# A change to a kernel

A Trainium2 kernel in raw Bass. Each change is traced through the code before it is run; then its result is given, and at the end why.

## The inputs

From the reference program:

~~~python
D_MODEL = 1024
BATCH = 1
SEQ = 256
DEPTH = 2
HEAD_DIM = 64
A_HEADS = D_MODEL // (4 * HEAD_DIM)
A_VDIM = 2 * HEAD_DIM
B_HEADS = D_MODEL // (2 * HEAD_DIM)
C_HEADS = D_MODEL // HEAD_DIM
Q_BLOCK = 128
N_GROUPS = 4
EXPERTS_PER_GROUP = 4
N_EXPERTS = N_GROUPS * EXPERTS_PER_GROUP
TOP_K = 2
D_EXPERT = D_MODEL
MOE_BLOCK = 128
EPS = 1e-6
N_EVEN = (DEPTH + 1) // 2
N_ODD = DEPTH // 2
kernel_name = 'hybrid_diff_stickbreak_fox_hmoe'
_drawn_inputs = setup_inputs
def setup_inputs(seed: int = 0) -> dict:
    key = jax.random.key(seed)
    ks = iter(jax.random.split(key, 32))
    nrm = lambda shape, scale: jax.random.normal(next(ks), shape, jnp.float32) * scale
    gain = lambda shape: 1.0 + nrm(shape, 0.02)
    d = D_MODEL
    return {
        'x': nrm((BATCH, SEQ, d), 1.0),
        'norm_mix_g': gain((DEPTH, d)),
        'norm_ffn_g': gain((DEPTH, d)),
        'ab_w_in': nrm((N_EVEN, d, 3 * d), d ** -0.5),
        'a_q_gain': gain((N_EVEN, HEAD_DIM)),
        'a_k_gain': gain((N_EVEN, HEAD_DIM)),
        'a_lam_q1': nrm((N_EVEN, HEAD_DIM), 0.1),
        'a_lam_k1': nrm((N_EVEN, HEAD_DIM), 0.1),
        'a_lam_q2': nrm((N_EVEN, HEAD_DIM), 0.1),
        'a_lam_k2': nrm((N_EVEN, HEAD_DIM), 0.1),
        'a_subln_g': gain((N_EVEN, A_VDIM)),
        'ab_w_out': nrm((N_EVEN, d, d), d ** -0.5),
        'c_w_in': nrm((N_ODD, d, 3 * d + C_HEADS), d ** -0.5),
        'c_b_f': jax.random.uniform(next(ks), (N_ODD, C_HEADS), jnp.float32, 2.0, 5.0),
        'c_q_gain': gain((N_ODD, HEAD_DIM)),
        'c_k_gain': gain((N_ODD, HEAD_DIM)),
        'c_w_out': nrm((N_ODD, d, d), d ** -0.5),
        'moe_w_group': nrm((DEPTH, d, N_GROUPS), d ** -0.5),
        'moe_b_group': nrm((DEPTH, N_GROUPS), 0.01),
        'moe_w_router': nrm((DEPTH, d, N_EXPERTS), d ** -0.5),
        'moe_b_router': nrm((DEPTH, N_EXPERTS), 0.01),
        'moe_w_gate': nrm((DEPTH, N_EXPERTS, d, D_EXPERT), d ** -0.5),
        'moe_w_up': nrm((DEPTH, N_EXPERTS, d, D_EXPERT), d ** -0.5),
        'moe_w_down': nrm((DEPTH, N_EXPERTS, D_EXPERT, d), D_EXPERT ** -0.5),
    }
def setup_inputs(seed=0):
    import zlib
    import numpy as np
    out = dict(_drawn_inputs(seed))
    spreads = {}
    factors = {'a_lam_k2': 3.506,
     'c_q_gain': 8.0,
     'c_k_gain': 5.213,
     'moe_b_group': 4.358,
     'moe_b_router': 5.781}
    for name, (base, spread) in spreads.items():
        noise = np.random.default_rng([zlib.crc32(name.encode()), seed]).standard_normal(out[name].shape)
        drawn = base * np.exp(spread * noise) if base else spread * noise
        out[name] = __import__('jax').numpy.asarray(drawn.astype(out[name].dtype))
    for name, factor in factors.items():
        out[name] = (out[name] * factor).astype(out[name].dtype)
    return out
~~~

## The kernel

This version passes the check below. Parts that the changes do not touch are left out, as marked.

~~~python
import math
from contextlib import ExitStack
import concourse.bass as bass
from concourse import mybir
F32 = mybir.dt.float32
F32R = mybir.dt.float32r
BF16 = mybir.dt.bfloat16
I32 = mybir.dt.int32
ALU = mybir.AluOpType
ACT = mybir.ActivationFunctionType
AX_X = mybir.AxisListType.X
P = 128
D = 1024
T = 256
# ... lines 15 to 18 left out
COLS = 512
UNITS = 6
UNIT = SUB * D
HD = 64
A_HEADS, B_HEADS, C_HEADS = 4, 8, 16
JOBS = 8
N_GROUPS, PER_GROUP = 4, 4
N_EXPERTS = N_GROUPS * PER_GROUP
# ... lines 27 to 30 left out
QUAD = 4
# ... lines 32 to 37 left out
SLOTS = 64
ROUNDS = T // SLOTS
EPS = 1e-6
NEG = -1e30
SW = 3 * P
LAYERS = 2
LAM_INIT = 0.8 - 0.6 * math.exp(-0.3 * 0)
STEPS = 2 * UNITS
SCALE = HD ** -0.5
ROOTS_EVEN = 5
# ... lines 48 to 55 stand in the diff
            return ctx.enter_context(nc.semaphore(f"{name}_{layer}"))
        self.rsq_in = shared["rsq_in"]
        self.rsq_guess = shared["rsq_guess"]
        self.hn_ready = shared["hn_ready"]
        self.w_high = shared["w_high"]
        self.w_low = shared["w_low"]
        self.out_psum = shared["out_psum"]
        self.x_mixed = shared["x_mixed"]
        self.ht_psum = shared["ht_psum"]
        self.ht_ready = shared["ht_ready"]
        self.proj_psum = shared["proj_psum"]
        self.proj_out = shared["proj_out"]
# ... lines 68 to 71 left out
        self.squared = sem("squared")
        self.sumsq_psum = sem("sumsq_psum")
        self.root_done = sem("root_done")
# ... lines 75 to 111 left out
def trunk(nc, x, norm_mix_g, norm_ffn_g, ab_w_in, a_q_gain, a_k_gain, a_lam_q1, a_lam_k1, a_lam_q2,
          a_lam_k2, a_subln_g, ab_w_out, c_w_in, c_b_f, c_q_gain, c_k_gain, c_w_out, moe_w_group,
          moe_b_group, moe_w_router, moe_b_router, moe_w_gate, moe_w_up, moe_w_down, out):
    with ExitStack() as ctx:
# ... lines 116 to 151 left out
        squares = [pT_flat[:, COLS * i:COLS * (i + 1)] for i in range(2)]
# ... lines 153 to 171 left out
        slide = sb("slide", [P, 126])
# ... lines 173 to 181 left out
        lam_in = probs_flat[:, SW:SW + 4 * HD].rearrange("p (a b) -> p a b", a=4)
        lam_prod = probs_flat[:, SW + 4 * HD:SW + 6 * HD].rearrange("p (a b) -> p a b", a=2)
        lam_s = sb("lam_s", [P, 4])
# ... lines 185 to 192 left out
        root_y = sb("root_y", [P, T])
        root_t = root_ln
# ... lines 195 to 198 left out
        root_parts = probs_flat[0:96, 5 * T:5 * T + T // 2].bitcast(BF16)
# ... lines 200 to 218 left out
        take = root_y[:, P:P + NT * SLOTS].rearrange("p (t s) -> p t s", t=NT)
# ... lines 220 to 222 left out
        bank = [ctx.enter_context(nc.psum_tensor(f"bank{i}", [P, COLS], F32)) for i in range(8)]
        ACC, GATE, UP, Y, MISC = bank[0:4], bank[4], bank[5], bank[6], bank[7]
        O_BANK, SUM_BANK = bank[6], bank[7]
# ... lines 226 to 238 left out
        lam_sums = sem("lam_sums")
        lam_exp = sem("lam_exp")
# ... lines 241 to 253 left out
        shared = {name: sem(name) for name in (
            "rsq_in", "rsq_guess", "hn_ready", "w_high", "w_low",
            "out_psum", "x_mixed", "ht_psum", "ht_ready",
            "proj_psum", "proj_out", "o_psum", "o_ready", "scores_psum", "exp_done")}
# ... lines 258 to 265 left out
        norm_steps = [sum(2 for k, _ in units if k == "norm") for units in PLAN]
        SUBLN, SUB_AT = 4, JOBS - 2
        def is_b(layer, job):
            return layer == 0 and job >= A_HEADS
        def score_banks(layer, j):
            first = (2, 4, 0)[(j - A_HEADS) % 3] if is_b(layer, j) else 2 + 2 * (j % 2)
            return bank[first:first + 2]
# ... lines 273 to 282 left out
        def expert_rhs(u, s, half):
            return ring[u][:, s * D + HALF * half:s * D + HALF * (half + 1)]
        def maps_before(layer, job):
            return job + max(0, job - A_HEADS) if layer == 0 else 2 * job
        def roots_before(layer, which):
            names = ("mix", "qk") + (("sub",) if layer == 0 else ()) + ("ffn0", "ffn1")
            return names.index(which) + 1 + ROOTS_EVEN * layer
        def place(k, u):
            return PLACES[UNITS * k + u]
        def turns(quad, k):
            return quad * QUAD + k
        def used(s, quad, k, u):
            slot, lap = place(k, u)
# ... lines 296 to 302 stand in the diff
            return normed[:, t, HALF * h:HALF * (h + 1)].rearrange("p (q s) -> p s q", s=SUB)[:, s, :]
        def gains(table, layer, h, n):
            g = table[:, layer, SUB * h:SUB * (h + 1)]
            return g.rearrange("p (c a) -> p c a", a=1).to_broadcast([P, SUB, n])
        def on_diagonal(maps):
            return maps[:, 0:SW].rearrange("p (b k) -> p b k", b=3)[:, 0:3:2, :]
        def map_cols(i):
            return slice(0, P) if i == 0 else slice(P, SW)
        block = ctx.enter_context(nc.Block())
        @block.sync
        def _(sp):
# ... lines 314 to 339 left out
            for i, (q, k) in enumerate(((a_q_gain, a_k_gain), (c_q_gain, c_k_gain))):
                for j, g in enumerate((q, k)):
                    for m in range(2):
                        load(g_qk[HD * m:HD * (m + 1), i, j:j + 1],
# ... lines 344 to 364 left out
            for layer in range(LAYERS):
                s = layers[layer]
                for u in range(UNITS):
                    sp.wait_ge(s.proj_psum, STEPS * layer + 2 * u + 2)
# ... lines 369 to 371 left out
                sp.wait_ge(s.scores_psum, 2 * JOBS * (layer + 1))
                load_unit(layer, OVER_QK, OVER_QK - UNITS, 1)
                sp.wait_ge(s.o_ready, JOBS * layer + JOBS)
# ... lines 375 to 384 left out
                with sp.Fori(0, last_quad) as quad:
                    first = (quad & (N_EXPERTS // QUAD - 1)) * QUAD
                    next_first = ((quad + 1) & (N_EXPERTS // QUAD - 1)) * QUAD
                    for i in [*range(RING + 1, QUAD_UNITS), *range(RING + 1)]:
# ... lines 389 to 395 left out
                        load_unit(layer, slot, u, (first if i > RING else next_first) + k)
# ... lines 397 to 411 left out
        def _(pool):
            steps = [0]
            def own(ins):
                steps[0] += 1
                ins.then_inc(pool_step, 1)
                pool.wait_ge(pool_step, steps[0])
# ... lines 418 to 429 left out
            own(pool.memset(slide[:, :], 0.0))
            for g in range(3):
                made(pool.memset(slide[0:HD, 30 + 32 * g:31 + 32 * g], 1.0))
                made(pool.memset(slide[HD:P, 31 + 32 * g:32 + 32 * g], 1.0))
# ... lines 434 to 462 left out
        def _(act):
            act.preload_act_table_set("natural_log_exp_and_others")
            steps = [0]
            def own(ins):
                steps[0] += 1
                ins.then_inc(act_step, 1)
                act.wait_ge(act_step, steps[0])
# ... lines 470 to 472 left out
            def weights_high(layer, u):
                s = layers[layer]
                act.wait_ge(s.unit_loaded[u], WIN)
                if u >= 2:
                    act.wait_ge(s.proj_psum, STEPS * layer + 2 * (u - 1))
                for h in range(2):
                    part = slice(SUB * h, SUB * (h + 1))
                    act.activation(w_high[u % 2][:, part, :], win_view(u)[:, part, :],
                                   ACT.Copy).then_inc(s.w_high, 1)
            def root_guess(s, n, r, c0, c1, scale=1.0):
                act.wait_ge(s.rsq_in, n)
                own(act.activation(root_ln[0:r, c0:c1], root_x[0:r, c0:c1], ACT.Ln, scale=scale))
                act.activation(root_y[0:r, c0:c1], root_ln[0:r, c0:c1], ACT.Exp, scale=-0.5
                               ).then_inc(s.rsq_guess, 1)
            def slots_free(layer, j):
                s = layers[layer]
                if j >= 2 and is_b(layer, j - 2):
                    act.wait_ge(s.o_psum, JOBS * layer + j - 1)
                elif j >= 2:
                    act.wait_ge(s.t_psum, maps_before(layer, j - 1))
            def exponentials(layer, j):
                s = layers[layer]
                banks = score_banks(layer, j)
                if is_b(layer, j):
                    if j >= 2 and is_b(layer, j - 2):
                        act.wait_ge(s.t_psum, maps_before(layer, j - 1))
                    elif j >= 2:
                        act.wait_ge(s.o_psum, JOBS * layer + j - 1)
                    z = pT[:, 2 * (j % 2):2 * (j % 2) + 2, :]
                    for m in range(2):
                        act.wait_ge(s.scores_psum, 2 * JOBS * layer + 2 * j + m + 1)
                        last = act.activation(z[:, m, :], banks[m][:, 0:SW], ACT.Abs)
                    own(last)
                    own(act.activation(z, z, ACT.Exp, scale=-1.0))
                    act.activation(z, z, ACT.Ln, bias=1.0).then_inc(s.b_ln, 1)
                    return
                for m in range(2):
# ... lines 510 to 514 left out
                    for i in range(NT):
                        k = 2 * m + i
                        last = act.activation(probs[:, slot, map_cols(i)], b[:, map_cols(i)], ACT.Exp,
# ... lines 518 to 520 left out
            def second(layer, j):
                s = layers[layer]
                if is_b(layer, j):
                    slots_free(layer, j)
                    for m in range(2):
                        slot = 2 * (j % 2) + m
                        act.wait_ge(s.t_psum, maps_before(layer, j) + m + 1)
                        act.activation(probs[:, slot, :], score_banks(layer, j)[m][:, 0:SW], ACT.Exp
                                       ).then_inc(s.exp_done, 1)
                    return
                act.wait_ge(s.t_psum, maps_before(layer, j) + 1)
                if j >= 2:
                    act.wait_ge(s.o_psum, JOBS * layer + j - 1)
                act.activation(pT[:, 2 * (j % 2), :], bank[0][:, 0:SW], ACT.Copy).then_inc(s.pt_act, 1)
            def output(layer, j):
                s = layers[layer]
                act.wait_ge(s.o_psum, JOBS * layer + j + 1)
                act.activation(oT[:, j, :], O_BANK[:, 0:T], ACT.Copy).then_inc(s.o_ready, 1)
                if layer == 0 and j < A_HEADS:
                    act.wait_ge(s.o_ready, JOBS * layer + j + 1)
                    act.activation(o_squares[:, j, :], oT[:, j, :], ACT.Square
                                   ).then_inc(s.o_squared, 1)
            for layer in range(LAYERS):
# ... lines 544 to 549 left out
                    sum_squares(s, t)
                root_guess(s, roots_before(layer, "mix"), P, 0, NT)
                if not whole(layer, 0):
                    weights_high(layer, 0)
                act.wait_ge(s.ht_psum, 8 * layer + 4)
                act.wait_ge(s.ht_ready, 8 * layer + 4)
                for h in range(2):
                    part = slice(SUB * h, SUB * (h + 1))
                    act.activation(h_high[:, part, :], hT[:, part, :], ACT.Copy
                                   ).then_inc(tokens_high, 1)
# ... lines 560 to 565 stand in the diff
                        act.wait_ge(s.proj_out, STEPS * layer + j + 1)
                        if done >= 2:
                            act.wait_ge(s.sumsq_psum, done - 1)
                        c = first + 2 * (j % 2)
                        act.activation(squares[done % 2],
                                       qkT[:, c:c + 2, :].rearrange("p a b -> p (a b)"), ACT.Square
                                       ).then_inc(s.squared, 1)
                        done += 1
                    if j == 1 and layer == 1:
                        act.wait_ge(s.forget_abs, 1)
# ... lines 576 to 586 stand in the diff
                    if 1 <= i < JOBS + 1:
                        second(layer, i - 1)
                    if i >= 2:
                        output(layer, i - 2)
                    if layer == 0 and i == SUB_AT:
                        root_guess(s, roots_before(layer, "sub"), P, 0, T)
                for t in range(NT):
                    for h in range(2):
                        act.wait_ge(s.x_mixed, 4 * layer + 2 * t + h + 1)
                        act.activation(unread[2 * t + h],
# ... lines 597 to 599 left out
                    root_guess(s, roots_before(layer, f"ffn{t}"), P, t, t + 1, 1.0 / D)
                    if t == 1:
                        act.wait_ge(rt_shift, layer + 1)
                        act.activation(rt[:, 2], rt[:, 1], ACT.Exp).then_inc(rt_exp, 1)
# ... lines 604 to 608 left out
                act.activation(rt[:, 12, :, 1:2], rt[:, 12, :, 0:1], ACT.Exp).then_inc(rt_gap_exp, 1)
# ... lines 610 to 613 left out
                with act.Fori(0, last_quad + 1) as quad:
                    for k in range(QUAD):
                        now, after = turns(quad, k + 1), turns(quad, k + 2)
                        act.wait_ge(*used(s, quad, k, 1))
                        act.activation(sig, GATE[:, :], ACT.Exp, scale=-1.0).then_inc(s.gate_exp, 1)
# ... lines 619 to 622 left out
        def _(dve):
            steps = [0]
            def own(ins):
                steps[0] += 1
                ins.then_inc(dve_step, 1)
                dve.wait_ge(dve_step, steps[0])
            ts, tt, stt = nc.vector.tensor_scalar, nc.vector.tensor_tensor, nc.vector.scalar_tensor_tensor
            def root_in(s, src, r, c0, c1, count):
                ts(root_x[0:r, c0:c1], src, 1.0 / count, EPS, ALU.mult, ALU.add).then_inc(s.rsq_in, 1)
            def root_out(s, n, r, c0, c1):
                xs, ys, tmp = root_x[0:r, c0:c1], root_y[0:r, c0:c1], root_t[0:r, c0:c1]
                dve.wait_ge(s.rsq_guess, n)
                own(stt(tmp, xs, -0.5, ys, ALU.mult, ALU.mult))
                own(tt(tmp, tmp, ys, ALU.mult))
                return stt(ys, tmp, 1.5, ys, ALU.add, ALU.mult)
            def root(s, n, src, r, c0, c1, count):
                root_in(s, src, r, c0, c1, count)
                return root_out(s, n, r, c0, c1)
            def leave_transposed(layer, n, table, groups, first_bank):
                s = layers[layer]
                for g in groups:
                    t, h = g // 2, g % 2
                    dve.wait_ge(s.ht_psum, 8 * layer + 4 * n + g + 1)
                    tt(hT[:, SUB * h:SUB * (h + 1), P * t:P * (t + 1)],
                       bank[first_bank + g][:, :].rearrange("p (c t) -> p c t", c=SUB),
                       gains(table, layer, h, P), ALU.mult).then_inc(s.ht_ready, 1)
            def mix_norm(layer):
                s = layers[layer]
                dve.wait_ge(squares_summed, 3 * NT * layer + NT)
                own(root(s, roots_before(layer, "mix"), ssq[:, 0:NT], P, 0, NT, D))
                for t in range(NT):
                    ts(hn[:, t, :], x_sb[:, t, :], root_y[:, t:t + 1], None, ALU.mult
# ... lines 655 to 659 left out
            def mixed_and_normed(layer):
                s = layers[layer]
                def add(q):
                    dve.wait_ge(s.out_psum, 4 * layer + q + 1)
                    xq = x_sb[:, q // 2, HALF * (q % 2):HALF * (q % 2 + 1)]
                    tt(xq, bank[2 + q][:, :], xq, ALU.add).then_inc(s.x_mixed, 1)
                def norm(t):
                    xs, ys, tmp = root_x[:, t:t + 1], root_y[:, t:t + 1], root_t[:, t:t + 1]
# ... lines 668 to 670 left out
                    dve.wait_ge(s.rsq_guess, roots_before(layer, f"ffn{t}"))
                    own(stt(tmp, xs, -0.5 / D, ys, ALU.mult, ALU.mult))
                    own(tt(tmp, tmp, ys, ALU.mult))
# ... lines 674 to 683 left out
            def make_tables():
                dve.wait_ge(params_loaded, PARAMS)
                dve.wait_ge(consts_made, CONSTS)
                tt(earlier[:, :, :], desc4[:, :].rearrange("p (a j) -> p a j", a=1).to_broadcast(
# ... lines 688 to 692 left out
                for m in range(2):
                    last = tt(lam_prod[:, m, :], lam_in[:, 2 * m, :], lam_in[:, 2 * m + 1, :], ALU.mult)
                own(last)
                nc.vector.tensor_reduce(lam_s[:, 0:2], lam_prod, AX_X, ALU.add).then_inc(lam_sums, 1)
# ... lines 697 to 700 left out
                dve.wait_ge(lam_exp, 1)
                own(tt(neg_lam[:, :], lam_s[:, 3:4], lam_s[:, 2:3], ALU.subtract))
                own(ts(neg_lam[:, :], neg_lam[:, :], -LAM_INIT, None, ALU.add))
            def first(layer, j):
                s = layers[layer]
                if is_b(layer, j):
                    return
                for m in range(2):
                    slot = 2 * (j % 2) + m
                    dve.wait_ge(s.scores_psum, 2 * JOBS * layer + 2 * j + m + 1)
                    for i in range(NT):
                        k = 2 * m + i
                        last = nc.vector.tensor_reduce(nmax[:, j % 2, k:k + 1],
                                                       score_banks(layer, j)[m][:, map_cols(i)],
                                                       AX_X, ALU.max,
                                                       negate=True)
                    last.then_inc(s.max_ready, 1)
            def second(layer, j):
                s = layers[layer]
                slot = 2 * (j % 2)
                if is_b(layer, j):
                    dve.wait_ge(s.b_ln, j - A_HEADS + 1)
                    for m in range(2):
                        z = pT[:, slot + m, :]
                        own(stt(z, score_banks(layer, j)[m][:, 0:SW], 0.0, z, ALU.max, ALU.add))
                        diagonal = z.rearrange("p (b k) -> p b k", b=3)[:, 0:3:2, :]
                        tt(diagonal, diagonal,
                           strict[:, :].rearrange("p (a k) -> p a k", a=1).to_broadcast([P, 2, P]),
                           ALU.mult).then_inc(s.p_ready, 1)
                    return
                dve.wait_ge(s.exp_done, 2 * JOBS * layer + 2 * j + 2)
                own(nc.vector.reciprocal(rinv[:, j % 2, :], rsum[:, j % 2, :]))
                if layer == 0:
                    own(ts(rinv[:, j % 2, 2:4], rinv[:, j % 2, 2:4], neg_lam[:, :], None, ALU.mult))
                    for i in range(NT):
                        p1 = probs[:, slot, map_cols(i)]
                        last = ts(p1, p1, rinv[:, j % 2, i:i + 1], None, ALU.mult)
                    own(last)
                    for i in range(NT):
                        p1, p2 = probs[:, slot, map_cols(i)], probs[:, slot + 1, map_cols(i)]
                        last = stt(p1, p2, rinv[:, j % 2, 2 + i:3 + i], p1, ALU.mult, ALU.add)
                    last.then_inc(s.p_ready, 1)
                    return
                for m in range(2):
                    for i in range(NT):
                        k = 2 * m + i
                        p1 = probs[:, slot + m, map_cols(i)]
                        last = ts(p1, p1, rinv[:, j % 2, k:k + 1], None, ALU.mult)
                    last.then_inc(s.p_ready, 1)
            def third(layer, j):
# ... lines 751 to 754 left out
                if j >= 2:
                    dve.wait_ge(s.o_psum, JOBS * layer + j - 1)
                nc.vector.tensor_copy(pT[:, 2 * (j % 2) + 1, :], bank[1][:, 0:SW]).then_inc(s.pt_dve, 1)
            def tokens_low(layer):
                for h in range(2):
                    part = slice(SUB * h, SUB * (h + 1))
                    dve.wait_ge(tokens_high, 2 * layer + h + 1)
                    tt(h_low[:, part, :], hT[:, part, :], h_high[:, part, :].bitcast(F32),
                       ALU.subtract).then_inc(tokens_low_made, 1)
            def weights_low(layer, u):
                s = layers[layer]
                for h in range(2):
                    part = slice(SUB * h, SUB * (h + 1))
                    dve.wait_ge(s.w_high, 2 * split(layer, u) + h - 1)
                    tt(w_low[u][:, part, :], win_view(u)[:, part, :],
                       w_high[u % 2][:, part, :].bitcast(F32), ALU.subtract).then_inc(s.w_low, 1)
            def forget_gate(s):
# ... lines 772 to 777 left out
                own(stt(lf, z, 0.0, ln1, ALU.min, ALU.subtract))
# ... lines 779 to 781 left out
                own(tt(z, z, cum[0][:, :], ALU.subtract))
                own(nc.vector.tensor_copy(cum[1][:, :], z))
                own(tt(z, z, cum[1][:, :], ALU.subtract))
                own(nc.vector.tensor_copy(cum[2][:, :], z))
                for g in range(3):
                    r = slice(32 * g, 32 * (g + 1))
# ... lines 788 to 791 left out
            def first_of(row_max, values, out_ap):
                own(tt(rt[:, 3], values, spread(row_max, [P, NT, 4]), ALU.is_equal))
                d = desc4[:, :].rearrange("p (a k) -> p a k", a=1).to_broadcast([P, NT, 4])
                own(tt(rt[:, 4], rt[:, 3], d, ALU.mult))
                own(nc.vector.tensor_reduce(rt[:, 5, :, 0:1], rt[:, 4], AX_X, ALU.max))
                own(tt(out_ap, d, spread(rt[:, 5, :, 0:1], [P, NT, 4]), ALU.is_equal))
            def route(layer):
# ... lines 799 to 802 left out
                for t in range(NT):
                    last = stt(lg[:, t, :], MISC[:, NR * t:NR * (t + 1)], root_y[:, t:t + 1],
                               b_rt[:, layer, :], ALU.mult, ALU.add)
                own(last)
                groups = lg[:, :, 0:N_GROUPS]
                experts = lg[:, :, N_GROUPS:NR].rearrange("p t (g e) -> p t g e", g=N_GROUPS)
                own(reduce(rt[:, 0, :, 0:1], groups, AX_X, ALU.max))
                tt(rt[:, 1], groups, spread(rt[:, 0, :, 0:1], [P, NT, 4]), ALU.subtract
                   ).then_inc(rt_shift, 1)
                first_of(rt[:, 0, :, 0:1], groups, rt[:, 6])
                in_group = rt[:, 6].rearrange("p t (g a) -> p t g a", a=1).to_broadcast(
                    [P, NT, N_GROUPS, PER_GROUP])
                for t in range(NT):
                    last = tt(picked[:, t], experts[:, t], in_group[:, t], ALU.mult)
# ... lines 817 to 826 left out
                tt(pairs(0), other, this, ALU.is_gt)
                own(tt(pairs(1), other, this, ALU.is_equal))
                own(tt(pairs(1), pairs(1), before, ALU.mult))
                own(tt(pairs(0), pairs(0), pairs(1), ALU.add))
                own(reduce(rt[:, 8], pairs(0), AX_X, ALU.add))
                own(ts(rt[:, 10], rt[:, 8], 2.0, None, ALU.is_lt))
                for t in range(NT):
                    last = tt(chosen_bf[:, t].rearrange("p (g e) -> p g e", g=N_GROUPS), in_group[:, t],
# ... lines 835 to 854 left out
                own(tt(rt[:, 11], rt[:, 10], rt[:, 9], ALU.subtract))
                own(tt(rt[:, 5], rt[:, 11], rt[:, 7], ALU.mult))
                own(reduce(rt[:, 0, :, 2:3], rt[:, 5], AX_X, ALU.add))
                tt(rt[:, 12, :, 0:1], rt[:, 0, :, 2:3], rt[:, 0, :, 1:2], ALU.subtract
# ... lines 859 to 865 left out
                own(tt(rt[:, 13, :, 3:4], rt[:, 13, :, 2:3], rt[:, 12, :, 1:2], ALU.mult))
                tt(rt[:, 3], rt[:, 9], spread(rt[:, 13, :, 2:3], [P, NT, 4]), ALU.mult)
                own(tt(rt[:, 4], rt[:, 11], spread(rt[:, 13, :, 3:4], [P, NT, 4]), ALU.mult))
                own(tt(rt[:, 3], rt[:, 3], rt[:, 4], ALU.add))
                for t in range(NT):
                    last = tt(weight_of[:, t, 0:N_EXPERTS].rearrange("p (g e) -> p g e", g=N_GROUPS),
# ... lines 872 to 878 left out
            def make_take(layer, n):
                for t in range(NT):
                    last = ts(take[:, t, :], slot_id[:, 0, :],
                              slot_of[:, t, bass.ds(n, 1)], root_y[:, t:t + 1],
# ... lines 883 to 890 left out
            def leave_tokens(layer, n):
                g = gain_ffn[:, layer, :].rearrange("p (h s a) -> p s h a", h=2, a=1)
                dve.wait_ge(layers[layer].xt_psum, n)
                tt(xT, MISC[:, :].rearrange("p (s h t) -> p s h t", s=SUB, h=2),
                   g.to_broadcast([P, SUB, 2, SLOTS]), ALU.mult).then_inc(layers[layer].xt_ready, 1)
            own(nc.vector.memset(wf3[:, :, :], 0.0))
            nc.vector.memset(b_f[:, :], 0.0).then_inc(forget_zeroed, 1)
            nc.vector.memset(slot_of[:, :, ROUNDS * N_EXPERTS:], -1.0).then_inc(forget_zeroed, 1)
            for layer in range(LAYERS):
                s = layers[layer]
                mix_norm(layer)
                if not whole(layer, 0):
                    weights_low(layer, 0)
                    dve.wait_ge(s.forget_psum, 1)
                    tokens_low(layer)
                spreads = norm_steps[layer]
# ... lines 907 to 913 stand in the diff
                        is_k = 1 if 2 * g >= spreads else 0
                        q2 = qkT[:, 2 * g:2 * g + 2, :].rearrange("p a b -> p (a b)")
                        stt(q2, q2, g_qk[:, layer, is_k:is_k + 1], bank[2 + g % 4][:, :],
                            ALU.mult, ALU.mult).then_inc(s.root_applied, 1)
# ... lines 918 to 923 stand in the diff
                    else:
                        c = at + 2 * (j % 2)
                        dst = qkT[:, c:c + 2, :].rearrange("p a b -> p (a b)")
                    if kind == "scaled":
                        ts(dst, bank[j % 2][:, :], SCALE, None, ALU.mult).then_inc(s.proj_out, 1)
                    else:
                        nc.vector.tensor_copy(dst, bank[j % 2][:, :]).then_inc(s.proj_out, 1)
                    if to_split and j == 0:
                        weights_low(layer, to_split)
                    if whole(layer, 0) and j == 1:
                        tokens_low(layer)
# ... lines 935 to 958 stand in the diff
                    if layer == 0 and i == SUB_AT:
                        dve.wait_ge(s.o_sumsq, 1)
                        root_in(s, SUM_BANK[:, 0:T], P, 0, T, P)
                    if layer == 0 and i == SUB_AT + 1:
                        root_out(s, roots_before(layer, "sub"), P, 0, T).then_inc(s.root_done, 1)
                    if layer == 0 and i == SUB_AT + 2:
                        for g in range(2):
                            dve.wait_ge(s.sub_spread, g + 1)
                            o2 = oT[:, 2 * g:2 * g + 2, :].rearrange("p a b -> p (a b)")
# ... lines 968 to 978 left out
                with dve.Fori(0, last_quad + 1) as quad:
                    for k in range(QUAD):
# ... lines 981 to 986 left out
                        tt(sig, GATE[:, :], sig, ALU.mult).then_inc(s.gate_act, 1)
                        dve.wait_ge(s.gate_act, turns(quad, k + 1))
                        dve.wait_ge(*used(s, quad, k, 3))
                        tt(hid, UP[:, :], sig, ALU.mult).then_inc(s.hid_ready, 1)
# ... lines 991 to 1003 left out
        def _(pe):
            mm = nc.tensor.matmul
            def tokens_across(layer, n, groups, first_bank):
                s = layers[layer]
                for g in groups:
# ... lines 1009 to 1017 left out
            def scores(layer, j):
                s = layers[layer]
                banks = score_banks(layer, j)
                if layer == 0:
                    cq, ck = (j, A_HEADS + j) if j < A_HEADS else (4 + j, 8 + j)
                else:
                    cq, ck = j, JOBS + j
                if is_b(layer, j) and j == A_HEADS + 2:
                    pe.wait_ge(s.pt_act, A_HEADS)
                elif is_b(layer, j) and j > A_HEADS + 2:
                    pe.wait_ge(s.exp_done, 2 * JOBS * layer + 2 * (j - 2))
                elif j >= 2:
                    pe.wait_ge(s.exp_done, 2 * JOBS * layer + 2 * (j - 1))
                if is_b(layer, j):
                    for m in range(2):
                        r = slice(HD * m, HD * (m + 1))
                        mm(banks[m][:, 0:T], qkT[r, ck, 0:P], qkT[r, cq, 0:T], start=True,
                           stop=False, skip_group_check=True)
                    for m in range(2):
                        r = slice(HD * m, HD * (m + 1))
                        mm(banks[m][:, T:SW], qkT[r, ck, P:T], qkT[r, cq, P:T], start=False,
                           stop=False, skip_group_check=True).then_inc(s.scores_psum, 1)
                    return
                for m in range(2):
                    if layer == 0:
                        mm(banks[m][:, 0:SW], ident_bf[:, :], bias_a[:, j, :], start=True, stop=False,
                           skip_group_check=True)
                        continue
                    head = sel_head[:, 2 * j + m:2 * j + m + 1]
                    mm(banks[m][:, 0:SW], head.to_broadcast([96, P]), cum_neg[:, :], start=True,
                       stop=False, skip_group_check=True)
                    mm(on_diagonal(banks[m]), ident_bf[:, :], on_diagonal(mask_causal), start=False,
                       stop=False, skip_group_check=True)
                for i in range(NT):
                    for m in range(2):
                        r = slice(HD * m, HD * (m + 1))
                        last = mm(banks[m][:, map_cols(i)], qkT[r, cq, P * i:P * (i + 1)],
                                  qkT[r, ck, 0:P * (i + 1)], start=False, stop=(i == NT - 1),
                                  skip_group_check=True)
                        if i == NT - 1:
                            last.then_inc(s.scores_psum, 1)
            def across(layer, j):
                s = layers[layer]
                n = maps_before(layer, j)
                for m in range(maps_before(layer, j + 1) - n):
                    slot = 2 * (j % 2) + m
                    pe.wait_ge(s.p_ready, n + m + 1)
                    if is_b(layer, j):
                        b, soft = score_banks(layer, j)[m], pT[:, slot, :]
                        mm(b[:, 0:SW], neg_from[:, :], soft, start=False, stop=False,
                           skip_group_check=True)
                        mm(b[:, P:T], neg_ones[:, :], soft[:, T:SW], start=False, stop=False,
                           skip_group_check=True)
                        mm(on_diagonal(b), ident_bf[:, :], on_diagonal(mask_strict), start=False,
                           stop=True, skip_group_check=True).then_inc(s.t_psum, 1)
                        continue
                    if j >= 1:
                        pe.wait_ge(s.pt_dve if m else s.pt_act, j)
                    for k in range(3):
                        last = nc.tensor.transpose(bank[m][:, P * k:P * (k + 1)],
                                                   probs[:, slot, P * k:P * (k + 1)], ident[:, :])
                    last.then_inc(s.t_psum, 1)
            def weighted_values(layer, j):
                s = layers[layer]
                if is_b(layer, j):
                    pe.wait_ge(s.exp_done, 2 * JOBS * layer + 2 * j + 2)
# ... lines 1084 to 1087 left out
                if j >= 1:
                    pe.wait_ge(s.o_ready, JOBS * layer + j)
                source = probs if is_b(layer, j) else pT
                slot = 2 * (j % 2)
                if layer == 0 and j < A_HEADS:
                    heads = [(slice(0, P), P * j, P)]
                else:
                    at = HALF + P * (j - A_HEADS) if layer == 0 else P * j
                    heads = [(slice(HD * m, HD * (m + 1)), at + HD * m, HD) for m in range(2)]
                for k in range(NT):
                    for m, (r, col, n) in enumerate(heads):
                        w = source[:, slot + m, 0:T] if k == 0 else source[:, slot + m, T:SW]
                        last = mm(O_BANK[r, P * k:T], v_sb[:, k, col:col + n], w, start=(k == 0),
                                  stop=(k == NT - 1), skip_group_check=True)
                last.then_inc(s.o_psum, 1)
            def sub_sums(s):
                pe.wait_ge(s.o_squared, SUBLN)
                for j in range(SUBLN):
                    last = mm(SUM_BANK[32 * j:32 * (j + 1), 0:T], slide_all[:, 31:63],
                              o_squares[:, j, :], start=True, stop=True, skip_group_check=True)
                last.then_inc(s.o_sumsq, 1)
            def sub_spread(s):
                pe.wait_ge(s.root_done, 2)
                for g in range(2):
                    for c in range(2):
                        h = 32 * (2 * g + c)
                        last = mm(SUB_BANKS[g][:, T * c:T * (c + 1)],
                                  ident[:, h:h + 1].to_broadcast([P, P]), root_y[:, :],
# ... lines 1116 to 1118 left out
            for layer in range(LAYERS):
# ... lines 1120 to 1124 left out
                if layer == 1:
                    pe.wait_ge(forget_loaded, FORGET)
                    for c in range(NC):
                        last = mm(O_BANK[0:96, 0:T], wf3[:, c, :], hT[:, c, :], start=(c == 0),
                                  stop=(c == NC - 1))
                    last.then_inc(s.forget_psum, 1)
                normed = norm_steps[layer]
                def spread_roots(g0, g1):
                    for g in range(g0, g1):
                        if g >= 4:
                            pe.wait_ge(s.root_applied, g - 3)
                        for c in range(2):
                            for m in range(2):
                                k = 2 * (2 * g + c) + m
                                last = mm(bank[2 + g % 4][HD * m:HD * (m + 1), T * c:T * (c + 1)],
# ... lines 1140 to 1145 stand in the diff
                    else:
                        pe.wait_ge(tables_made, A_HEADS)
                    pe.wait_ge(s.root_applied, normed)
                    scores(layer, 0)
                    scores(layer, 1)
# ... lines 1151 to 1159 stand in the diff
                    products = [(high, h_high), (low, h_high), (high, h_low)]
                    if whole(layer, u):
                        pe.wait_ge(s.unit_loaded[u], WIN)
                        products = [(win_view(u), hT)]
                    else:
                        pe.wait_ge(s.w_high, 2 * split(layer, u))
                        pe.wait_ge(tokens_high, 2 * layer + 2)
                    for n, (w, x_part) in enumerate(products):
                        if n == 1:
# ... lines 1169 to 1176 stand in the diff
                                if kind == "v":
                                    t = j % 2
                                    last = mm(bank[j % 2][:, :], x_part[:, c, P * t:P * (t + 1)],
                                              w[:, c, :], start=(n == 0 and c == 0),
                                              stop=(final and c == NC - 1))
                                    continue
                                col = P * (2 * (j % 2) + half)
                                last = mm(bank[j % 2][:, T * half:T * (half + 1)],
                                          w[:, c, col:col + P], x_part[:, c, :],
# ... lines 1186 to 1208 stand in the diff
                if layer == 0:
                    pe.wait_ge(s.sub_applied, 2)
                pe.wait_ge(wout_loaded, 32 * (layer + 1))
                pe.wait_ge(s.o_ready, JOBS * layer + JOBS)
                pe.wait_ge(s.exp_done, 2 * JOBS * layer + 2 * JOBS)
                for q in range(4):
                    t, h = q // 2, q % 2
                    for c in range(NC):
                        last = mm(bank[2 + q][:, :], oT[:, c, P * t:P * (t + 1)],
# ... lines 1218 to 1225 left out
                for i in range(NT):
                    for h in range(2):
# ... lines 1228 to 1230 left out
                        for c in range(SUB * h, SUB * (h + 1)):
                            last = mm(MISC[:, NR * i:NR * (i + 1)], hT[:, c, P * i:P * (i + 1)],
                                      w_rt[:, layer, c, :], start=(c == 0), stop=(c == NC - 1))
                last.then_inc(logits_psum, 1)
                def residual(q):
                    mm(ACC[q][:, :], ident[:, :], x_sb[:, q // 2, HALF * (q % 2):HALF * (q % 2 + 1)],
# ... lines 1237 to 1243 left out
                for k, terms in ranks:
                    for n, (w, t) in enumerate(terms):
                        last = mm(Y[:, N_EXPERTS * k:N_EXPERTS * (k + 1)], w[:, :], chosen_bf[:, t, :],
                                  start=(n == 0), stop=(n == len(terms) - 1))
                last.then_inc(rank_psum, 1)
                def gather(n):
                    pe.wait_ge(s.take_ready, n)
                    for t in range(NT):
                        for h in range(2):
                            last = mm(MISC[SLOTS * h:SLOTS * (h + 1), :], take[:, t, :],
# ... lines 1254 to 1262 left out
                def two_halves(b, left, quad, turn, units):
                    for h, u in enumerate(units):
# ... lines 1265 to 1267 left out
                        for k in range(SUB):
                            for half in range(2):
                                last = mm(b[SLOTS * half:SLOTS * (half + 1), :], left(h, k),
                                          expert_rhs(slot, k, half), start=(h == 0 and k == 0),
                                          stop=(h == 1 and k == SUB - 1))
                        last.then_inc(s.unit_used[slot], 1)
                def scatter(count, k):
                    pe.wait_ge(s.giveT_ready, count)
                    pe.wait_ge(s.y_out, count)
                    for t in range(NT):
                        for half in range(2):
                            r = slice(SLOTS * half, SLOTS * (half + 1))
                            mm(ACC[2 * t + half][:, :], giveT[k % 2][r, P * t:P * (t + 1)],
# ... lines 1281 to 1336 left out
~~~

## The check

Each version is built for the chip and then run in the instruction-level simulator with its race detector on. The run must end, and the outputs must be finite and agree with the reference within bounds. A version can fail by a data race, a semaphore race, a deadlock, NaN or inf, wrong values, a read of memory that it has not written, or a refusal by the build. The simulator fills memory that was never written with NaN and refuses most reads of bytes that still belong to an earlier tile.

## Change 1, to the kernel above

~~~diff
--- before.py
+++ after.py
@@ -48,8 +48,8 @@
 EVEN_UNITS = [("norm", 0), ("norm", 4), ("v", 0), ("scaled", 8), ("plain", 12), ("v", HALF)]
 ODD_UNITS = [("norm", 0), ("norm", 4), ("norm", 8), ("norm", 12), ("v", 0), ("v", HALF)]
 PLAN = [EVEN_UNITS, ODD_UNITS]
-SPREAD_FROM = (7, 10)
-EARLY_AT = ((STEPS - 1, 0), (STEPS - 1, 2))
+SPREAD_FROM, SPREAD_TO, SPREAD_AT = (7, 9), (11, 11), (0, 2)
+SCORED, ACROSS = 3, (1, 0)
 class LayerSignals:
     def __init__(self, nc, ctx, layer, shared):
         def sem(name):
@@ -296,7 +296,7 @@
             return s.unit_used[slot], quad * USES[slot] + (lap + 1)
         def spread_by(layer, j):
             groups, first = norm_steps[layer], SPREAD_FROM[layer]
-            return min(groups, max(0, -(-groups * (j - first + 1) // (STEPS - first))))
+            return min(groups, max(0, -(-groups * (j - first + 1) // (SPREAD_TO[layer] - first))))
         def spread(column, shape):
             return column.to_broadcast(shape)
         def by_chunk(normed, t, h, s):
@@ -560,6 +560,11 @@
                 done = 0
                 for j in range(STEPS):
                     kind, first = PLAN[layer][j // 2]
+                    if j == norm_steps[layer]:
+                        root_guess(s, roots_before(layer, "qk"), 96, 0, T)
+                        if layer == 0:
+                            act.wait_ge(lam_sums, 1)
+                            act.activation(lam_s[:, 2:4], lam_s[:, 0:2], ACT.Exp).then_inc(lam_exp, 1)
                     if j % 2 == 0 and j // 2 + 1 < UNITS:
                         weights_high(layer, j // 2 + 1)
                     if kind == "norm":
@@ -576,11 +581,6 @@
                         own(act.activation(forget[2], forget[1], ACT.Exp, scale=-1.0))
                         act.activation(forget[3], forget[2], ACT.Ln, bias=1.0
                                        ).then_inc(s.forget_ln, 1)
-                    if j == norm_steps[layer]:
-                        root_guess(s, roots_before(layer, "qk"), 96, 0, T)
-                        if layer == 0:
-                            act.wait_ge(lam_sums, 1)
-                            act.activation(lam_s[:, 2:4], lam_s[:, 0:2], ACT.Exp).then_inc(lam_exp, 1)
                 for i in range(JOBS + 2):
                     if i < JOBS:
                         exponentials(layer, i)
@@ -907,7 +907,20 @@
                 for j in range(STEPS):
                     kind, at = PLAN[layer][j // 2]
                     to_split = j // 2 + 1 if j % 2 == 0 and j // 2 + 1 < UNITS else None
-                    if to_split and j > 0:
+                    if j == norm_steps[layer]:
+                        dve.wait_ge(s.sumsq_psum, norm_steps[layer])
+                        own(root(s, roots_before(layer, "qk"), SUM_BANK[0:96, 0:T], 96, 0, T, HD))
+                        own(nc.vector.tensor_copy(root_parts[:, :], root_y[0:96, :]))
+                        own(tt(root_t[0:96, :], root_y[0:96, :], root_parts[:, :], ALU.subtract))
+                        for g in (1, 2):
+                            r = slice(32 * g, 32 * (g + 1))
+                            last = nc.vector.tensor_copy(root_parts[r, :], root_t[r, :])
+                        own(last)
+                        own(tt(root_t[64:96, :], root_t[64:96, :], root_parts[64:96, :],
+                               ALU.subtract))
+                        nc.vector.tensor_copy(root_parts[64:96, :], root_t[64:96, :]
+                                              ).then_inc(s.root_done, 1)
+                    elif to_split and j > 0:
                         weights_low(layer, to_split)
                     for g in range(spread_by(layer, j - 1), spread_by(layer, j)):
                         dve.wait_ge(s.root_spread, g + 1)
@@ -918,6 +931,8 @@
                     if j == STEPS - 1:
                         first(layer, 0)
                         first(layer, 1)
+                        second(layer, 0)
+                        first(layer, 2)
                     dve.wait_ge(s.proj_psum, STEPS * layer + j + 1)
                     if kind == "v":
                         dst = v_sb[:, j % 2, at:at + COLS]
@@ -935,24 +950,13 @@
                     if layer == 1 and j == 1:
                         forget_gate(s)
                     if j == norm_steps[layer]:
-                        dve.wait_ge(s.sumsq_psum, norm_steps[layer])
-                        own(root(s, roots_before(layer, "qk"), SUM_BANK[0:96, 0:T], 96, 0, T, HD))
-                        own(nc.vector.tensor_copy(root_parts[:, :], root_y[0:96, :]))
-                        own(tt(root_t[0:96, :], root_y[0:96, :], root_parts[:, :], ALU.subtract))
-                        for g in (1, 2):
-                            r = slice(32 * g, 32 * (g + 1))
-                            last = nc.vector.tensor_copy(root_parts[r, :], root_t[r, :])
-                        own(last)
-                        own(tt(root_t[64:96, :], root_t[64:96, :], root_parts[64:96, :],
-                               ALU.subtract))
-                        nc.vector.tensor_copy(root_parts[64:96, :], root_t[64:96, :]
-                                              ).then_inc(s.root_done, 1)
+                        weights_low(layer, to_split)
                         if layer == 0:
                             make_tables()
                 for i in range(JOBS + 2):
-                    if 1 <= i < JOBS + 1:
+                    if 2 <= i < JOBS + 1:
                         second(layer, i - 1)
-                    if 1 <= i < JOBS - 1:
+                    if SCORED <= i + 1 < JOBS:
                         first(layer, i + 1)
                     if 1 <= i < JOBS + 1:
                         third(layer, i - 1)
@@ -1140,6 +1144,14 @@
                                           sel_head[:, k:k + 1].to_broadcast([96, HD]),
                                           root_parts[:, :], start=True, stop=True)
                         last.then_inc(s.root_spread, 1)
+                def sums(j):
+                    pe.wait_ge(s.squared, j)
+                    for half in range(2):
+                        c = 2 * (j - 1) + half
+                        last = mm(SUM_BANK[0:96, 0:T], slide[:, 30 - 2 * c:126 - 2 * c],
+                                  squares[(j - 1) % 2][:, T * half:T * (half + 1)],
+                                  start=(c == 0), stop=(c == 2 * normed - 1))
+                    last.then_inc(s.sumsq_psum, 1)
                 def first_scores():
                     if layer == 1:
                         pe.wait_ge(s.cum_ready, 1)
@@ -1151,9 +1163,6 @@
                 for j in range(STEPS):
                     kind, at = PLAN[layer][j // 2]
                     u = j // 2
-                    if spread_by(layer, j):
-                        pe.wait_ge(s.root_done, 1)
-                    spread_roots(spread_by(layer, j - 1), spread_by(layer, j))
                     if j >= 2:
                         pe.wait_ge(s.proj_out, STEPS * layer + j - 1)
                     high, low = w_high[u % 2], w_low[u]
@@ -1169,8 +1178,19 @@
                             pe.wait_ge(s.w_low, 2 * split(layer, u))
                         if n == 2:
                             pe.wait_ge(tokens_low_made, 2 * layer + 2)
-                        if (j, n) == EARLY_AT[layer]:
+                        if j == normed and n == 1:
+                            sums(j)
+                        if n == SPREAD_AT[layer]:
+                            if spread_by(layer, j):
+                                pe.wait_ge(s.root_done, 1)
+                            spread_roots(spread_by(layer, j - 1), spread_by(layer, j))
+                        if (j, n) == (STEPS - 1, 0):
                             first_scores()
+                        if (j, n) == (STEPS - 1, 2):
+                            scores(layer, 2)
+                            if ACROSS[layer]:
+                                pe.wait_ge(s.proj_out, STEPS * layer + STEPS - 1)
+                                across(layer, 0)
                         final = n == len(products) - 1
                         for half in range(1 if kind == "v" else 2):
                             for c in range(NC):
@@ -1186,23 +1206,17 @@
                                           start=(n == 0 and half == 0 and c == 0),
                                           stop=(final and c == NC - 1), skip_group_check=True)
                     last.then_inc(s.proj_psum, 1)
-                    if 1 <= j <= normed:
-                        pe.wait_ge(s.squared, j)
-                        for half in range(2):
-                            c = 2 * (j - 1) + half
-                            last = mm(SUM_BANK[0:96, 0:T], slide[:, 30 - 2 * c:126 - 2 * c],
-                                      squares[(j - 1) % 2][:, T * half:T * (half + 1)],
-                                      start=(c == 0), stop=(c == 2 * normed - 1))
-                        last.then_inc(s.sumsq_psum, 1)
+                    if 1 <= j < normed:
+                        sums(j)
                 pe.wait_ge(s.proj_out, STEPS * layer + STEPS)
                 for i in range(JOBS + 2):
-                    if 1 <= i < JOBS - 1:
+                    if SCORED <= i + 1 < JOBS:
                         scores(layer, i + 1)
                     if i >= 2:
                         weighted_values(layer, i - 2)
                     if layer == 0 and i == SUB_AT:
                         sub_sums(s)
-                    if 1 <= i < JOBS + 1:
+                    if 1 + ACROSS[layer] <= i < JOBS + 1:
                         across(layer, i - 1)
                     if layer == 0 and i == SUB_AT + 2:
                         sub_spread(s)
~~~

### Trace

1. The hunks, in order.
 - Constants: `SPREAD_FROM` becomes (7, 9), `SPREAD_TO` is (11, 11), `SPREAD_AT` is (0, 2); `EARLY_AT` goes; `SCORED, ACROSS = 3, (1, 0)`.
 - `spread_by`: the divisor is now `SPREAD_TO[layer] - first`.
 - ACT, two hunks: the block at `j == norm_steps[layer]` (`root_guess`, then `lam_sums` wait and `lam_exp`) moves from the end of the step to before `weights_high`.
 - DVE: the root block (`sumsq_psum`, `root_parts`, `root_done`) moves to the top of that step and displaces `weights_low`.
 - DVE: `second(layer, 0)` and `first(layer, 2)` are added at j = 11.
 - DVE: `weights_low(layer, to_split)` is put after the copy-out and before `make_tables()`; the job loop starts later.
 - PE: `sums(j)` is a function; the last call sits at n == 1 of step `normed`.
 - PE: the root spread moves inside the product loop, at n 0 or 2; `first_scores` sits at (11, 0); `scores(layer, 2)` and, in layer 0, `across(layer, 0)` (bank 0) sit at (11, 2); the loop bounds follow.

2. Spread counts. Layer 0 has 4 groups and `norm_steps` 4: j = 6 gives 0, j = 7 gives 1, j = 8 gives 2, j = 9 gives 3, j = 10 and 11 give 4. Layer 1 has 8: j = 8 gives 0, j = 9 gives 4, j = 10 and 11 give 8. DVE and PE call the same function, so the group counts agree. All groups are issued before `first_scores` waits on `root_applied`. This closes.

3. Does n reach 1 and 2 at the steps used? `whole(layer, u)` gives a single product, and its body is left out. However, ACT calls `weights_high(layer, j // 2 + 1)` with no `whole` test, for u = 1..5. Only unit 0 has the test, `if not whole(layer, 0)`. The affected steps are 4 and 7..11, in units 2 to 5, which are prepared as split units. The printed calls point to three products there.

4. The moved `sums(4)` in layer 0. PE at j = 4, n = 1 waits for `w_low` of unit 2, which DVE makes at j = 2, where `to_split` is 2. It then waits `s.squared` 4. ACT raises that in its j = 3 trip after `proj_out` 4, the DVE copy of step 3. ACT's own wait there is `sumsq_psum` 2, raised by `sums(2)` at the end of PE step 2. So `sumsq_psum` reaches 4 and DVE's root block can start. The sums go to bank 7 while the projection uses bank 0. This closes.

5. ACT and DVE through step 4 of layer 0. ACT order at j = 4 is now:
 - `root_guess(s, roots_before(layer, "qk"), 96, 0, T)`, which waits `rsq_in`;
 - `act.wait_ge(lam_sums, 1)`;
 - the Exp into `lam_s[:, 2:4]`;
 - `weights_high(layer, j // 2 + 1)`, that is unit 3.
 DVE order at j = 4 is:
 - wait `sumsq_psum` 4 (met by step 4), `root_in`, wait `rsq_guess`, write `root_parts`, raise `root_done`;
 - no spread group, wait `proj_psum` 5, copy, `proj_out` 5;
 - `weights_low(layer, to_split)` with `to_split` = 4 // 2 + 1 = 3;
 - `make_tables()`.

6. Can ACT pass `lam_sums`? The increment is `nc.vector.tensor_reduce(lam_s[:, 0:2], lam_prod, AX_X, ALU.add).then_inc(lam_sums, 1)`, inside `make_tables`. Its one printed call is the one under `if layer == 0:` after `weights_low(layer, to_split)`. So ACT needs DVE to finish `weights_low(0, 3)` first.

7. Can DVE finish `weights_low(0, 3)`? Its first wait is `dve.wait_ge(s.w_high, 2 * split(layer, u) + h - 1)` with h = 0. The body of `split` is left out, but PE uses `pe.wait_ge(s.w_high, 2 * split(layer, u))` as the wait for both halves of unit u, and each unit raises `w_high` by 2. If unit 0 is whole, unit 3 is the third split unit: the wait is 5, against 4 raised by units 1 and 2. If unit 0 is split, the wait is 7, against 6. In both cases the missing increment comes from `weights_high(0, 3)`, which stands behind the `lam_sums` wait on ACT. DVE waits for ACT and ACT waits for DVE.

8. Could another increment break the cycle? `w_high` is raised only in the printed `weights_high`, all by ACT. The Trainium skill's page "PSUM — Partial Sum Buffer" describes the ScalarE and VectorE queues as strict FIFO, so a later activation does not overtake. The ACT wait also sits in ACT's own instruction stream, ahead of the weight copies. In the version before the change, ACT ran `weights_high(0, 3)` before its `lam_sums` wait, so DVE's split of unit 3 could complete and reach `make_tables`. The new ACT order removes that.

9. Does PE help? It can run step 4 (unit 2) and step 5. For step 6 it needs `w_high` of unit 3 and stops as well. It gives nothing to ACT or DVE. The cycle stands on every schedule.

10. Layer 1 in the same place: ACT at j = 8 has no `lam_sums` wait, so `weights_high(1, 5)` follows `root_guess` directly. It waits for the load of unit 5 and for `proj_psum` 20, which PE step 7 raises. DVE's `weights_low(1, 5)` then completes. The cycle is a layer 0 matter only.

11. The step 11 additions. `first(layer, 2)` overwrites `nmax[:, 0]`, read by the job 0 exponentials; `second(layer, 0)` before it waits for `exp_done` 2. `scores(layer, 2)` rewrites banks 2 and 3 after `exp_done` of job 0. `across(0, 0)` writes bank 0 after `proj_out` 11, the copy of step 10, while step 11 accumulates in bank 1. DVE's wait for `scores_psum` 6 is met by `scores(0, 2)` before PE waits for `p_ready`. In layer 1 both banks would be needed, and `ACROSS` is 0. These close.

12. Is there an earlier race in step 4? `root_parts` occupies `probs_flat` columns 1280 to 1343, `lam_in` columns 384 to 639 and `lam_prod` 640 to 767, so the early root block does not touch the lambda data. `SUM_BANK` is read after `sumsq_psum` 4, the last sum. No earlier fault shows.

13. Forecast: the single fault found is certain. At step 4 of layer 0, ACT waits for `lam_sums` before copying the high part of unit 3, and DVE waits for that high part before reaching `make_tables`, which raises `lam_sums`. The run should stop in a deadlock there, before any output is produced.

Verdict before the run: it deadlocks (chance of passing: 3 in 100).

### Result

The version deadlocked.

~~~text
DeadlockException: Deadlock detected!
simulate(): machine quiescent with 8 timeline(s) still parked — deadlock:
  Core 0: ACT waits for DVE, DVE waits for ACT.
  The program has branches, so an instruction said to be still to come may never run.
  Core 0: ACT is stuck at I-677 (Activation, kernel.py:567): lam_sums (Sem112) is 0 and must be >= 1. DVE I-1209 (TensorReduce, kernel.py:696) would add 1, but comes 8 instructions after I-1196, where DVE is stuck.
  Core 0: DVE is stuck at I-1196 (TensorTensor, kernel.py:769): w_high (Sem130) is 4 and must be >= 5. ACT I-680 (Activation, kernel.py:480) would add 1, but comes 2 instructions after I-677, where ACT is stuck; 17 more instructions would add to it.
  Core 0: PL is stuck at I-4784 (EventSemaphore, just after kernel.py:460): barrier_Pool_Activation_PE_DVE_SP_gather (Sem96) is 0 and must be >= 4. SP I-4781 (Drain, just after kernel.py:408) would add 1, but comes 205 instructions after I-136, where SP is stuck; 3 more instructions would add to it.
  Core 0: SP is stuck at I-136 (DMACopy, kernel.py:331): proj_psum (Sem136) is 6 and must be >= 8. PE I-2616 (Matmult, kernel.py:1204) would add 1, but comes 48 instructions after I-2566, where PE is stuck; 17 more instructions would add to it.
  Core 0: PE is stuck at I-2566 (EventSemaphore, just before kernel.py:1204): w_high (Sem130) is 4 and must be >= 6. ACT I-680 (Activation, kernel.py:480) would add 1, but comes 2 instructions after I-677, where ACT is stuck; 17 more instr
~~~

## Trying a fix

Steps 6 and 7 of the trace found this fault. The message confirms their cycle with `lam_sums` at 0 of 1 on ACT and `w_high` at 4 of 5 on DVE, which is the case in step 7 where unit 0 is whole. The `w_high` 4 of 6 is PE's line.

~~~diff
--- before.py
+++ after.py
@@ -563,9 +563,9 @@
                     if j == norm_steps[layer]:
                         root_guess(s, roots_before(layer, "qk"), 96, 0, T)
-                        if layer == 0:
-                            act.wait_ge(lam_sums, 1)
-                            act.activation(lam_s[:, 2:4], lam_s[:, 0:2], ACT.Exp).then_inc(lam_exp, 1)
                     if j % 2 == 0 and j // 2 + 1 < UNITS:
                         weights_high(layer, j // 2 + 1)
+                    if layer == 0 and j == norm_steps[layer]:
+                        act.wait_ge(lam_sums, 1)
+                        act.activation(lam_s[:, 2:4], lam_s[:, 0:2], ACT.Exp).then_inc(lam_exp, 1)
                     if kind == "norm":
                         act.wait_ge(s.proj_out, STEPS * layer + j + 1)
~~~

ACT now raises `w_high` to 6 before it waits for `lam_sums`. Its wait inside `weights_high(0, 3)` is `proj_psum` 4, already met, so DVE finishes `weights_low(0, 3)`, reaches `make_tables` and finds `lam_exp` raised afterwards. The early root guess stays first, and every semaphore total is unchanged. The remaining risk is a fault hidden behind the deadlock, in the new step 11 work or in storage shared through left-out lines; the printed waits there appear to close. Chance of passing: 86 in 100.

The patched version passed the check.

The run passes, which confirms that the cycle is broken and that the check finds no second fault behind it. The try names `proj_psum` 4 as the wait inside `weights_high(0, 3)`, but that function first waits for `s.unit_loaded[3]` too. The lines that raise it are left out, and the passing run shows that this wait is met. The patch cures the fault. It keeps the early `root_guess` and every other part of the change, and gives up only the early place of the `lam_exp` activation. Layer 1 has no such wait, so no other printed place needs mending. The patched version was not run on a chip.

## Why change 1 failed

The rule comes from the code and the message: each engine's stream stops at its own unmet wait, so an increment that stands later in that stream cannot help the engine that waits for it. In the passing kernel the `lam_sums` wait stood at the end of the step, after `weights_high`, and that order protected these lines.

These are real semaphore waits in the program, so a chip would hang too (not run).

The trace in hindsight. The forecast before the first run was right, and by the real cause. Steps 5 to 8 decided it, with the ACT order in step 5 and the wait of 5 against 4 in step 7. Step 12 gives "columns 1280 to 1343", but the slice `5 * T:5 * T + T // 2` is 1280 to 1407. Its conclusion stands, since `lam_prod` ends at 767. Steps 3 and 7 rested on the left-out bodies of `whole` and `split`. The message settles step 7's two cases in favour of a whole unit 0, and its `proj_psum` 6 bears out step 9. The patched version supports steps 4 and 11 in the simulator, not on a chip.

To carry over. When a block with a wait is moved earlier in one engine's stream, check whether the engine that raises that semaphore must first wait for work the moved wait now stands in front of.
